# Conditioned layer: retention, S5 state space, gated mixing, squared-ReLU MLP

A Trainium2 kernel in Tile, and a series of changes to it. Each change is traced through the code, then its result is given.

The kernel runs one layer over four super blocks of 512 prompt tokens, with 64 sample tokens carried along in super block `SS`. Weights stream by DMA into `raw` tiles, and ScalarE and GpSimd split each into a `whi` and `wlo` pair, so that TensorE forms each product from high and low parts in PSUM. Side work such as norms, S5 steps and outputs is written as Python generators, which `spawn` starts and `tick` advances between weight chunks. Large activations live in sixteen "u" slots, scratch in the "w2" and "w4" pools, and matmul results in the "pd" and "pm" banks. Tile orders conflicting accesses from the code order and gives each tile its slot at its first write.

## The inputs

The reference program's inputs, by name, type and shape:

~~~text
x_prompt: float32 [1, 2048, 1024]
x_sample: float32 [8, 8, 1024]
c_prompt: float32 [1, 1024]
c_sample: float32 [8, 1024]
state_ret: float32 [1, 8, 4, 128, 128]
state_ssm_re: float32 [1, 8, 32, 64]
state_ssm_im: float32 [1, 8, 32, 64]
w_ada: float32 [1, 1024, 6144]
b_ada: float32 [1, 6144]
norm1_g: float32 [1, 1024]
norm2_g: float32 [1, 1024]
w_in: float32 [1, 1024, 4608]
ssm_lambda_re: float32 [1, 32, 64]
ssm_lambda_im: float32 [1, 32, 64]
ssm_log_dt: float32 [1, 32]
ssm_b_re: float32 [1, 32, 64, 16]
ssm_b_im: float32 [1, 32, 64, 16]
ssm_c_re: float32 [1, 32, 16, 64]
ssm_c_im: float32 [1, 32, 16, 64]
ssm_d: float32 [1, 32, 16]
w_glu: float32 [1, 512, 512]
w_br: float32 [1, 512, 1024]
w_bs: float32 [1, 512, 1024]
w_out: float32 [1, 1024, 1024]
w_up: float32 [1, 1024, 4096]
w_down: float32 [1, 4096, 1024]
norm_f_g: float32 [1024]
~~~

## The kernel

This version passes the check below. Parts that the changes do not touch are left out, as marked.

~~~python
import math
from contextlib import ExitStack
import numpy as np
import concourse.bass as bass
import concourse.tile as tile
from concourse import mybir
from concourse._compat import with_exitstack
F32 = mybir.dt.float32
F32R = mybir.dt.float32r
I32 = mybir.dt.int32
AF = mybir.ActivationFunctionType
ALU = mybir.AluOpType
AX = mybir.AxisListType
P = 128
D = 1024
SB = 512
NSB = 4
SS = 1
H = 4
G = 32
EPS = 1e-6
RING, RAW = 5, 2
ADA_W = 6 * D
SPLITS = dict(q=0, k=512, v=1024, g=1536, u=2048, gr0=2560, gr1=3072, gs0=3584, gs1=4096)
C_ID, C_MASK, C_VD, C_OD, C_OD2, C_G128 = 0, 128, 256, 260, 264, 268
C_SMASK, C_RC, C_RS, C_SVD, C_SOD, C_SOD2, C_G8, C_BM, C_N = 272, 336, 464, 592, 596, 600, 604, 608, 616
def _constants():
    f32 = np.float32
    inv = (10000.0 ** (-(np.arange(64) / 64.0))).astype(f32)
    gam = 1.0 - 2.0 ** (-5.0 - np.arange(H))
    sc = 128.0 ** -0.5
    c = np.zeros((P, C_N))
    c[:, C_ID:C_ID + P] = np.eye(P)
    r = np.arange(P)
    tau = 8 * (r % 16) + r // 16
    c[:, C_MASK:C_MASK + P] = tau[None, :] >= tau[:, None]
    c[:, C_VD:C_VD + H] = gam[None] ** (-(tau[:, None] + 1.0)) * sc
    c[:, C_OD:C_OD + H] = 2.0 * gam[None] ** (tau[:, None] + 1.0)
    c[:, C_OD2:C_OD2 + H] = gam[None] ** (2.0 * (tau[:, None] + 1.0)) / 128.0
    c[:, C_G128:C_G128 + H] = gam[None] ** 128.0
    r = np.arange(64)
    t, b = r // 8, r % 8
    c[:64, C_SMASK:C_SMASK + 64] = (b[None, :] == b[:, None]) & (t[None, :] >= t[:, None])
    ang = ((16384 + t).astype(f32)[:, None] * inv[None]).astype(np.float64)
    c[:64, C_RC:C_RC + 64] = c[:64, C_RC + 64:C_RC + P] = np.cos(ang)
    c[:64, C_RS:C_RS + 64] = -np.sin(ang)
    c[:64, C_RS + 64:C_RS + P] = np.sin(ang)
    c[:64, C_SVD:C_SVD + H] = gam[None] ** (-(t[:, None] + 1.0)) * sc
    c[:64, C_SOD:C_SOD + H] = 2.0 * gam[None] ** (t[:, None] + 1.0)
    c[:64, C_SOD2:C_SOD2 + H] = gam[None] ** (2.0 * (t[:, None] + 1.0)) / 128.0
    c[:, C_G8:C_G8 + H] = gam[None] ** 8.0
    c[:64, C_BM:C_BM + 8] = b[:, None] == np.arange(8)[None]
    rot = np.zeros((NSB, P, 2, SB))
    pos = np.arange(SB)
    tok = 128 * (pos // 128) + 8 * (pos % 16) + pos % 128 // 16
    for s in range(NSB):
        ang = ((s * SB + tok).astype(f32)[None, :] * inv[:, None]).astype(np.float64)
        rot[s, :64, 0] = rot[s, 64:, 0] = np.cos(ang)
        rot[s, :64, 1] = np.sin(ang)
        rot[s, 64:, 1] = -np.sin(ang)
    return c.astype(f32), rot.astype(f32)
def raw_ap(t, offset, ap):
    return bass.AP(tensor=t.tensor, offset=t.offset + offset, ap=ap)
class Layer:
    def __init__(self, tc, es, i, o):
        self.tc, self.nc, self.i, self.o = tc, tc.nc, i, o
        pool = lambda name, bufs, **k: es.enter_context(tc.tile_pool(name=name, bufs=bufs, **k))
        self.const = pool("const", 1)
        self.up = pool("units", 16)
        self.ring = pool("ring", RING)
        self.raw = pool("raw", RAW)
        self.w2 = pool("w2", 6)
        self.w4 = pool("w4", 2)
        self.sm = pool("sm", 12)
        self.dram = pool("dram", 1, space=bass.MemoryType.DRAM)
        self.pd = pool("pd", 4, space=bass.MemoryType.PSUM)
        self.pm = pool("pm", 4, space=bass.MemoryType.PSUM)
        self.fillers = []
    def unit(self, name, dt=F32, shape=(P, 4, 512)):
        return self.up.tile(list(shape), dt, tag="u", name=name)
    def work(self, name, shape, dt=F32):
        n = int(np.prod(shape[1:]))
        assert n <= 1024
        if n <= 512:
            return self.w2.tile(list(shape), dt, tag="w2", name=name)
        return self.w4.tile(list(shape), dt, tag="w4", name=name)
    def small(self, name, n, p=P):
        return self.sm.tile([p, n], F32, tag="s", name=name)
    def bank(self, name, shape):
        return self.pm.tile(list(shape), F32, tag="pm", name=name)
    def spawn(self, gen, wait=0):
        f = [gen, wait]
        self.fillers.append(f)
        if not wait:
            self.step(f)
        return f
    def step(self, f):
        try:
            f[1] = next(f[0]) or 1
        except StopIteration:
            self.fillers.remove(f)
    def tick(self):
        for f in list(self.fillers):
            f[1] -= 1
            if f[1] <= 0:
                self.step(f)
    def finish(self, *fs):
        while any(f in self.fillers for f in fs):
            self.tick()
# ... lines 110 to 128 left out
    def plan(self, names):
        self.names = list(names)
        self.stream = [(n, v) for n in names for v in self.views(n)]
        self.fetched, self.split, self.used = 0, 0, 0
        self.rawq, self.wq = {}, {}
        self.at = 0
    def fetch(self):
        if self.fetched < len(self.stream):
            t = self.raw.tile([P, 2, 512], F32, name="wraw")
            self.nc.sync.dma_start(t, self.stream[self.fetched][1])
            self.rawq[self.fetched] = t
            self.fetched += 1
    def refill(self):
        nc = self.nc
        if self.split < len(self.stream):
            raw = self.rawq.pop(self.split)
            hi = self.ring.tile([P, 2, 512], F32R, name="whi")
            lo = self.ring.tile([P, 2, 512], F32R, name="wlo")
            nc.scalar.activation(hi, raw, AF.Copy)
            nc.gpsimd.tensor_sub(lo, raw, hi)
            self.wq[self.split] = (hi, lo)
            self.split += 1
        self.fetch()
    def weight(self, name):
        assert self.stream[self.used][0] == name, (self.stream[self.used][0], name)
        self.used += 1
        return self.wq.pop(self.used - 1)
    def block(self, name, kind, src, evac=None, sample=None, order="k"):
# ... lines 157 to 161 left out
        if order != "jd":
            banks = [self.pd.tile([P, 512], F32, tag="pd", name=f"pd_{name}") for _ in range(4)] if kind else []
            sb = self.bank(f"ps_{name}", [P, 512]) if sample else None
        def products(k, j, w, kk, cols):
            hi, lo = w
            if kind == "T":
# ... lines 168 to 174 left out
            for z, (a, b) in enumerate(mm):
                nc.tensor.matmul(banks[j][:, cols], a, b, start=(k == 0 and z == 0),
                                 stop=(k == nk - 1 and z == 2))
        def sample_products(k, w, kk):
            st = sample[0](k)
            m = st.shape[-1]
            for z in range(2):
                nc.tensor.matmul(sb[:m], st, w[z][:, kk], start=(k == 0 and z == 0),
                                 stop=(k == nk - 1 and z == 1))
# ... lines 184 to 213 left out
        if order == "jd":
            ws += [self.weight(name[:3] + "b") for _ in range(2)]
            self.at += 1
            for j in range(4):
                for d in range(2):
                    bk = self.pd.tile([P, 512], F32, tag="pd", name=f"pd_{name}")
# ... lines 220 to 264 left out
        if sample:
            for u in range(nu):
                for kk in range(2):
                    sample_products(2 * u + kk, ws[u], kk)
                self.tick()
                self.refill()
            self.spawn(sample[1](sb))
    def rsqrt(self, v, n, p=P):
        nc = self.nc
        y = self.small("y", n, p)
        t = self.small("t", n, p)
        nc.vector.tensor_scalar(y.bitcast(I32), v.bitcast(I32), -0.5, 1597463007.0, op0=ALU.mult, op1=ALU.add)
        for _ in range(3):
            nc.vector.tensor_mul(t, v, y)
            nc.vector.tensor_mul(t, t, y)
            nc.vector.tensor_scalar(t, t, -0.5, 1.5, op0=ALU.mult, op1=ALU.add)
            nc.vector.tensor_mul(y, y, t)
        return y
    def row_rstd(self, x, p=P):
        nc = self.nc
        ss = self.small("ss", 2, p)
        for h in range(2):
            junk = self.work("junk", [p, 512])
            nc.scalar.activation(junk, x[:, 512 * h:512 * h + 512], AF.Square, accum_out=ss[:, h:h + 1])
        yield 1
        v = self.small("v", 1, p)
        nc.vector.tensor_scalar(v, ss[:, 0:1], ss[:, 1:2], 1.0 / D, op0=ALU.add, op1=ALU.mult)
        nc.vector.tensor_scalar(v, v, EPS, None, op0=ALU.add)
        return self.rsqrt(v, 1, p)
    def now(self, gen):
        while True:
            try:
                next(gen)
            except StopIteration as e:
                return e.value
    def norm_t(self, x, s, b, hh, hl, j, xn=None):
        nc = self.nc
        r = yield from self.row_rstd(x)
        if xn is None:
            xn = self.work("xn", [P, D])
        nc.vector.tensor_scalar(xn, x, r, None, op0=ALU.mult)
        yield 2
        pts = []
        for q in range(2):
            pt = self.bank("pt", [P, 4, P])
            for a in range(4):
                k = 4 * q + a
                nc.tensor.transpose(pt[:, a], xn[:, k * P:k * P + P], self.ident)
            pts.append(pt)
        yield 1
        for q in range(2):
            self.norm_out(pts[q], q, s, b, hh, hl, j)
            yield 1
    def norm_out(self, pt, q, s, b, hh, hl, j):
        nc = self.nc
        m = self.work("m", [P, 4, P])
        for a in range(4):
            k = 4 * q + a
            nc.vector.tensor_scalar(m[:, a], pt[:, a], s[:, k:k + 1], b[:, k:k + 1], op0=ALU.mult, op1=ALU.add)
        c = slice(j * P, j * P + P)
        nc.scalar.activation(hh[q][:, :, c], m, AF.Copy)
        nc.gpsimd.tensor_sub(hl[q][:, :, c], m, hh[q][:, :, c])
    def norm_sample(self, x, s, b, st):
        nc = self.nc
        r = yield from self.row_rstd(x, 64)
        xn = self.work("xn", [64, D])
        nc.vector.tensor_scalar(xn, x, r, None, op0=ALU.mult)
        yield 2
        pt = self.bank("pt", [P, 8, 8, 8])
        for k in range(8):
            nc.tensor.transpose(pt[:, k], xn[:, k * P:k * P + P], self.ident[:64, :64])
        yield 1
        m = self.work("m", [P, 8, 8, 8])
        nc.vector.tensor_mul(m, pt, s[:, :, None, 1:9].to_broadcast([P, 8, 8, 8]))
        nc.vector.tensor_add(m, m, b[:, :, None, 1:9].to_broadcast([P, 8, 8, 8]))
        self.split_sample(st, m.rearrange("p k t b -> p k (t b)"))
    def split_sample(self, st, m):
        nc = self.nc
        nc.scalar.activation(st[:, :, 0:64], m, AF.Copy)
        nc.vector.tensor_sub(st[:, :, 64:P], m, st[:, :, 0:64])
    def sample_t(self, x, n, name):
        pt = self.bank(name, [P, n, 64])
        for k in range(n):
            self.nc.tensor.transpose(pt[:, k], x[:, k * P:k * P + P], self.ident[:64, :64])
        return pt
    def sample_sum(self, sb):
        t = self.work("st", [64, 512])
        self.nc.scalar.activation(t, sb[64:P], AF.Copy)
        self.nc.vector.tensor_add(t, t, sb[0:64])
        return t
    def setup(self):
        nc, i = self.nc, self.i
        cst = self.const
        V = nc.vector
        dma = nc.sync.dma_start
        self.c = c = cst.tile([P, C_N], F32, name="cpk")
# ... lines 361 to 363 left out
        dma(c, i["cpk"])
        self.ident = c[:, C_ID:C_ID + P]
        self.mask = c[:, C_MASK:C_MASK + P]
        self.modd = self.dram.tile([9, ADA_W], F32, name="modd")
        self.usc = self.dram.tile([512, 512], F32, name="usc")
        self.usc2 = self.dram.tile([512, 64], F32, name="usc2")
        self.ysc = self.dram.tile([512, 512], F32, name="ysc")
        self.ysc2 = self.dram.tile([512, 64], F32, name="ysc2")
        self.s5c = self.dram.tile([8, P, 2048], F32, name="s5c")
        self.modT = cst.tile([P, 48, 9], F32, name="modT")
        self.s1 = cst.tile([P, 8, 9], F32, name="s1")
        self.s2 = cst.tile([P, 8, 9], F32, name="s2")
        self.gT = cst.tile([P, 2, 8], F32, name="gT")
        self.R = cst.tile([P, H, P], F32, name="R")
        self.cT = cst.tile([P, 8, 41], F32R, name="cT")
        s5 = self.s5_setup()
        next(s5)
        gn = self.work("gn", [16, P])
        dma(gn[0:8], i["norm1_g"].rearrange("o (k p) -> (o k) p", p=P))
        dma(gn[8:16], i["norm2_g"].rearrange("o (k p) -> (o k) p", p=P))
        wa = [self.unit("wa") for _ in range(8)]
        wv = i["w_ada"][0].rearrange("(k p) n -> p k n", p=P)
        def load(n):
            for a in range(2):
                dma(wa[2 * n + a], wv[:, 4 * a:4 * a + 4, 512 * n:512 * n + 512])
        load(0)
        ba = self.unit("ba", shape=(9, 2048))
        dma(ba, raw_ap(i["b_ada"], 0, [[0, 9], [1, 2048]]))
        load(1)
        xu = [self.unit("x0", shape=(P, 2, D)) for _ in range(2)]
        for j in range(2):
            self.x_rows(xu[0][:, j], 0, j)
        load(2)
        load(3)
        for j in range(2, 4):
            self.x_rows(xu[1][:, j - 2], 0, j)
        for _ in range(RAW):
            self.fetch()
        th = self.work("th", [9, D])
        nc.scalar.activation(th, cc, AF.Tanh, scale=0.5)
        V.scalar_tensor_tensor(th, th, 1.0, cc, op0=ALU.add, op1=ALU.mult)
        V.tensor_scalar(th, th, 0.5, None, op0=ALU.mult)
        pt = self.bank("pt", [P, 8, 9])
        for k in range(8):
            nc.tensor.transpose(pt[:, k], th[:, k * P:k * P + P], self.ident[:9, :9])
        pg = self.bank("pg", [P, 16])
        nc.tensor.transpose(pg, gn, self.ident[:16, :16])
        z = self.work("z", [P, 8, 41])
        V.memset(z, 0.0)
        V.tensor_copy(self.cT, z)
        V.tensor_copy(z[:, :, 0:9], pt)
        nc.scalar.activation(self.cT[:, :, 0:9], z[:, :, 0:9], AF.Copy)
        V.tensor_sub(self.cT[:, :, 32:41], z[:, :, 0:9], self.cT[:, :, 0:9])
        V.tensor_copy(self.gT.rearrange("p a k -> p (a k)"), pg)
        V.memset(self.R, 0.0)
        for _ in range(4):
            next(s5)
        self.hh = [self.unit("hh", F32R) for _ in range(2)]
        self.hl = [self.unit("hl", F32R) for _ in range(2)]
        s, bs = self.s1[:, :, 0], self.modT[:, 0:8, 0]
        pts = {}
        for n in range(4):
            pa = self.pd.tile([P, 512], F32, tag="pd", name=f"ps_ada{n}")
            for k in range(8):
                nc.tensor.matmul(pa[:9], z[:, k, 0:9], wa[2 * n + k // 4][:, k % 4], start=(k == 0), stop=(k == 7))
            if n in (1, 2):
                j = n - 1
                x = xu[0][:, j]
                r = self.now(self.row_rstd(x))
                V.tensor_scalar(x, x, r, None, op0=ALU.mult)
                for q in range(2):
                    pts[j, q] = self.bank("pt", [P, 4, P])
                    for a in range(4):
                        k = 4 * q + a
                        nc.tensor.transpose(pts[j, q][:, a], x[:, k * P:k * P + P], self.ident)
            self.mod_out(n, pa[0:9], ba[:, 512 * n:512 * n + 512])
            if n == 3:
                self.scales(n)
            elif n == 0:
                next(s5)
            else:
                next(s5)
        for j in range(2):
            for q in range(2):
                self.norm_out(pts[j, q], q, s, bs, self.hh, self.hl, j)
        for _ in range(RING):
            self.refill()
        for j in range(2, 4):
            self.spawn(self.norm_t(xu[1][:, j - 2], s, bs, self.hh, self.hl, j, xu[1][:, j - 2]))
        self.late_setup = s5
    def mod_out(self, n, p, bias):
        nc = self.nc
        t = self.work("mt", [9, 512])
        nc.vector.tensor_add(t, p, bias)
        if n in (4, 5, 10, 11):
            nc.sync.dma_start(self.modd[:, 512 * n:512 * n + 512], t)
        pt = self.pd.tile([P, 4, 9], F32, tag="pd", name="ptm")
        for a in range(4):
            nc.tensor.transpose(pt[:, a], t[:, a * P:a * P + P], self.ident[:9, :9])
        nc.vector.tensor_copy(self.modT[:, 4 * n:4 * n + 4], pt)
    def scales(self, n):
        V = self.nc.vector
        s, o, g = (self.s1, 8, 0) if n == 3 else (self.s2, 32, 1)
        V.tensor_scalar(s, self.modT[:, o:o + 8], 1.0, None, op0=ALU.add)
        V.tensor_mul(s, s, self.gT[:, g, :, None].to_broadcast([P, 8, 9]))
    def ada(self, n):
        nc, i = self.nc, self.i
        def evac(sb):
            t = self.work("mt", [9, 512])
            bi = self.work("bi", [9, 512])
            nc.sync.dma_start(bi, raw_ap(i["b_ada"], 512 * n, [[0, 9], [1, 512]]))
            nc.scalar.activation(t, sb[32:41], AF.Copy)
            yield 2
            nc.vector.tensor_add(t, t, bi)
            nc.vector.tensor_add(t, t, sb[0:9])
            if n in (4, 5, 10, 11):
                nc.sync.dma_start(self.modd[:, 512 * n:512 * n + 512], t)
            yield 1
            pt = self.bank("pt", [P, 4, 9])
            for a in range(4):
                nc.tensor.transpose(pt[:, a], t[:, a * P:a * P + P], self.ident[:9, :9])
            yield 1
            nc.vector.tensor_copy(self.modT[:, 4 * n:4 * n + 4], pt)
            if n == 9:
                self.scales(n)
        self.block(f"ada{n}", None, None, sample=(lambda k: self.cT[:, k], evac))
    def mod_row(self, t, n, p=P):
        if p == P:
            src = raw_ap(self.modd, n * D, [[0, P], [1, D]])
        else:
            src = raw_ap(self.modd, ADA_W + n * D, [[0, 8], [ADA_W, 8], [1, D]])
        self.nc.sync.dma_start(t, src)
    def s5_setup(self):
        nc, i = self.nc, self.i
        cst = self.const
        V = nc.vector
        self.cs5 = cs5 = cst.tile([P, 5, G], F32, name="cs5")
        self.carry = cst.tile([P, G], F32, name="carry")
        self.g0 = cst.tile([P, G], F32, name="g0")
        W = self.unit("s5w", shape=(P, 32, 64))
        cnt = [0]
        def new():
            cnt[0] += 1
            return W[:, cnt[0] - 1]
# ... lines 508 to 522 left out
        dcol = cst.tile([P, G], F32, name="dcol")
# ... lines 524 to 659 left out
        yield
        Ca = self.unit("s5ca", shape=(P, G, 64))
        Sa = self.unit("s5sa", shape=(P, G, 64))
        tm = [self.unit("s5tm", shape=(P, 2, G, 32)) for _ in range(2)]
        V.memset(Ca[:, :, 0], 1.0)
        V.memset(Sa[:, :, 0], 0.0)
        V.tensor_copy(Ca[:, :, 1], co[:, G:])
        V.tensor_copy(Sa[:, :, 1], s[:, G:])
        er, ei = r, z
        for n in (2, 4, 8, 16, 32):
            e1r, e1i = Ca[:, :, n // 2], Sa[:, :, n // 2]
            q1, q2 = t1[:, :, 0], t2[:, :, 0]
            V.tensor_mul(q1, e1r, e1r)
            V.tensor_mul(q2, e1i, e1i)
            V.tensor_sub(er[:, 0:G], q1, q2)
            V.scalar_tensor_tensor(ei[:, 0:G], e1r, 2.0, e1i, op0=ALU.mult, op1=ALU.mult)
            sh = [P, G, n]
            b0, b1 = er[:, 0:G, None].to_broadcast(sh), ei[:, 0:G, None].to_broadcast(sh)
            for eng, m, x0, x1, op, dst in ((V, tm[0], b0, b1, ALU.subtract, Ca), (nc.gpsimd, tm[1], b1, b0, ALU.add, Sa)):
                q1, q2 = m[:, 0, :, 0:n], m[:, 1, :, 0:n]
                eng.tensor_tensor(q1, Ca[:, :, 0:n], x0, op=ALU.mult)
                eng.tensor_tensor(q2, Sa[:, :, 0:n], x1, op=ALU.mult)
                eng.tensor_tensor(dst[:, :, n:2 * n], q1, q2, op=op)
        V.tensor_scalar(Sa[0:64], Sa[0:64], -1.0, None, op0=ALU.mult)
        yield
        for st in range(8):
            g4 = slice(4 * st, 4 * st + 4)
            pk = self.unit("s5pk", shape=(P, 2048))
            bx = self.unit("s5bx", shape=(P, 2048))
            bp = bx[:, 0:960].rearrange("p (g e) -> p g e", g=4)
            bt, bu = (bx[:, a:a + 512].rearrange("p (g e m) -> p g e m", g=4, m=16) for a in (1024, 1536))
            w1 = pk[:, 0:512].rearrange("p (g q) -> p g q", g=4)
            m1 = pk[:, 512:1024].rearrange("p (g t m) -> p g t m", g=4, m=16)
            kk = pk[:, 1024:1536].rearrange("p (g q) -> p g q", g=4)
            sh = [P, 4, 8, 16]
            bv = bp[:, :, 0:P].rearrange("p g (e m) -> p g e m", m=16)
            nc.gpsimd.memset(bp[:, :, P:240], 0.0)
            V.tensor_mul(bv, Bb[:, g4, None, :].to_broadcast(sh), vr[:, g4, :, None].to_broadcast(sh))
            V.tensor_mul(bt, Bs[:, g4, None, :].to_broadcast(sh), vs[:, g4, :, None].to_broadcast(sh))
            V.tensor_add(bv, bv, bt)
            nc.gpsimd.tensor_mul(m1, Cn[:, g4, None, :].to_broadcast(sh), pr[:, g4, :, None].to_broadcast(sh))
            nc.gpsimd.tensor_mul(bu, Cs[:, g4, None, :].to_broadcast(sh), pi[:, g4, :, None].to_broadcast(sh))
            nc.gpsimd.tensor_sub(m1, m1, bu)
            nc.scalar.activation(pk[:, 1536:1792].rearrange("p (g c) -> p g c", g=4), Ca[:, g4], AF.Copy)
            nc.scalar.activation(pk[:, 1792:2048].rearrange("p (g c) -> p g c", g=4), Sa[:, g4], AF.Copy)
            yield 2
            pw1 = self.bank("pw1", [P, 4, P])
            for g in range(4):
                nc.tensor.transpose(pw1[:, g], bp[:, g, 0:P], self.ident)
            pk1 = self.bank("pk1", [P, 4, P])
            for g in range(4):
                for t in range(8):
                    nc.tensor.matmul(pk1[:, g, 16 * t:16 * t + 16], bp[:, g, 112 - 16 * t:240 - 16 * t],
                                     Cn[:, 4 * st + g], start=True, stop=True)
            yield 1
            nc.scalar.activation(w1, pw1, AF.Copy)
            for g in range(4):
                V.scalar_tensor_tensor(kk[:, g], self.ident, dcol[:, 4 * st + g:4 * st + g + 1], pk1[:, g],
                                       op0=ALU.mult, op1=ALU.add)
            nc.sync.dma_start(self.s5c[st], pk)
            yield 1
    def s5(self, b, pace=6):
        nc = self.nc
        V = nc.vector
        smp = b == SS
        W = 72 if smp else 64
        cs5 = self.cs5
        usrc = self.usc.rearrange("(g m) (s c) -> s m g c", m=16, s=8)
        ydst = self.ysc.rearrange("(g m) (s c) -> s m g c", m=16, s=8)
        if smp:
# ... lines 730 to 733 left out
            XS = hs[:, 256:512].rearrange("p (g b) -> p g b", b=8)
# ... lines 735 to 738 left out
            yield 4
            ph = self.bank("ph", [P, 2, P])
            for a in range(2):
                nc.tensor.transpose(ph[:, a], sv[:, a].rearrange("q h p -> q (h p)"), self.ident)
            yield 1
            V.tensor_copy(hs[:, 0:256], ph.rearrange("p a q -> p (a q)"))
        def step(st, UT):
            st4 = st % 4
            g0 = 4 * st
            g4 = slice(g0, g0 + 4)
            pk = self.unit("s5p", shape=(P, 2048))
            nc.sync.dma_start(pk, self.s5c[st])
            w1, m1, kk = (pk[:, 512 * a:512 * a + 512].rearrange("p (g q) -> p g q", g=4) for a in range(3))
            C, S = (pk[:, 1536 + 256 * a:1792 + 256 * a].rearrange("p (g c) -> p g c", g=4) for a in range(2))
            yield 4
            px = self.bank("px", [P, 4, W])
            for g in range(4):
                nc.tensor.matmul(px[:, g], w1[:, g], UT[:, 4 * st4 + g], start=True, stop=True)
            yield 1
            tp = self.unit("s5t", shape=(P, 2048))
            t1, t2, Gt = (tp[:, 256 * a:256 * a + 256].rearrange("p (g c) -> p g c", g=4) for a in range(3))
            Hp, q = (tp[:, 768 + 288 * a:768 + 288 * a + 4 * W].rearrange("p (g c) -> p g c", g=4) for a in range(2))
            Y = UT[:, 4 * st4:4 * st4 + 4]
            X = px[:, :, 0:64]
# ... lines 763 to 765 left out
            if smp:
                V.tensor_copy(XS[:, g4], px[:, :, 64:72])
            V.tensor_add(t1, t1, t2)
            for g in range(4):
                V.tensor_tensor_scan(Gt[:, g], cs5[:, 0, g0 + g:g0 + g + 1].to_broadcast([P, 64]), t1[:, g],
                                     self.g0[:, g0 + g:g0 + g + 1], op0=ALU.mult, op1=ALU.add)
            yield 2
            V.tensor_copy(Hp[:, :, 0], self.carry[:, g4])
            V.tensor_mul(t1, Gt, C)
            V.tensor_mul(t2[0:64], Gt[64:P], S[64:P])
            V.tensor_mul(t2[64:P], Gt[0:64], S[0:64])
            V.tensor_sub(Hp[:, :, 1:64], t1[:, :, 0:63], t2[:, :, 0:63])
            V.tensor_sub(self.carry[:, g4], t1[:, :, 63], t2[:, :, 63])
            if smp:
                V.tensor_copy(Hp[:, :, 64:72], H0[:, g4])
            yield 2
            py = self.bank("py", [P, 4, W])
            for g in range(4):
                nc.tensor.matmul(py[:, g], kk[:, g], UT[:, 4 * st4 + g], start=True, stop=False)
                nc.tensor.matmul(py[:, g], m1[:, g], Hp[:, g], start=False, stop=True)
            yield 1
            nc.scalar.activation(q, py, AF.Square)
            V.tensor_scalar(q, q, 0.044715, 1.0, op0=ALU.mult, op1=ALU.add)
            V.tensor_mul(q, q, py)
            nc.scalar.activation(q, q, AF.Tanh, scale=math.sqrt(2.0 / math.pi))
            yield 1
            V.scalar_tensor_tensor(Y, q, 1.0, py, op0=ALU.add, op1=ALU.mult)
        UT = []
# ... lines 794 to 847 left out
    def retention(self, b, q, k, v, g, rh, rl):
        nc = self.nc
        V = nc.vector
        c = self.c
        sp = lambda t, n: t[:, n * P:n * P + P]
        def chunk(n):
            R = self.R
# ... lines 855 to 901 left out
    def head_rstd(self, sq, od, od2, p):
        V = self.nc.vector
        ms = self.small("ms", H, p)
        V.tensor_reduce(ms, sq[:p], axis=AX.X, op=ALU.add)
        V.tensor_mul(ms, ms, od2)
        V.tensor_scalar(ms, ms, EPS, None, op0=ALU.add)
        f = self.rsqrt(ms, H, p)
        V.tensor_mul(f, f, od)
        return f
    def retention_sample(self, z, st):
        nc = self.nc
        V = nc.vector
# ... lines 914 to 944 left out
        rts = {}
        def load(b):
            rts[b] = self.work("rt", [P, 2, H, P])
            nc.sync.dma_start(rts[b][:, 0], self.i["state_ret"][0, b].rearrange("h d e -> d h e"))
# ... lines 949 to 968 left out
        for h in range(H):
            nc.tensor.matmul(po[:, h], ib[:, h], vn[:, h], start=True, stop=False)
            nc.tensor.matmul(po[:, h], iT[:, h], self.ident, start=False, stop=True)
        yield 1
        nc.scalar.activation(t, po, AF.Square)
        f = self.head_rstd(t, c[:, C_SOD:C_SOD + H], c[:, C_SOD2:C_SOD2 + H], 64)
        V.tensor_mul(o, po, f[:, :, None].to_broadcast([64, H, P]))
        V.tensor_mul(o, o, gn)
        yield 3
        pt = self.sample_t(qk[:64, 1024:1536], H, "prs")
        yield 1
        self.split_sample(st, pt)
    def x_rows(self, t, b, j):
        src = raw_ap(self.i["x_prompt"], (b * SB + P * j) * D, [[D, 8], [8 * D, 16], [1, D]])
        return self.nc.sync.dma_start(t, src)
    def xs_rows(self, t):
        self.nc.sync.dma_start(t, raw_ap(self.i["x_sample"], 0, [[D, 8], [8 * D, 8], [1, D]]))
    def ln1(self, b):
        self.hh = [self.unit("hh", F32R) for _ in range(2)]
        self.hl = [self.unit("hl", F32R) for _ in range(2)]
        xu = [self.unit("xu", shape=(P, 2, D)) for _ in range(2)]
        for j in range(4):
            self.x_rows(xu[j // 2][:, j % 2], b, j)
        if b == SS:
            self.hS = self.unit("hS", F32R, shape=(P, 8, P))
            xs = self.unit("xs", shape=(64, D))
            self.xs_rows(xs)
        yield 4
        fs = []
        for j in range(4):
            fs.append(self.spawn(self.norm_t(xu[j // 2][:, j % 2], self.s1[:, :, 0], self.modT[:, 0:8, 0],
                                             self.hh, self.hl, j, xu[j // 2][:, j % 2])))
            yield 6
        if b == SS:
            fs.append(self.spawn(self.norm_sample(xs, self.s1, self.modT[:, 0:8], self.hS)))
        while any(f in self.fillers for f in fs):
            yield 1
    def run(self):
# ... lines 1007 to 1018 left out
                    names += [f"dn{g - 1}a", f"dn{g - 1}b"]
        self.plan(names)
        self.setup()
        late = iter(range(4, 12))
        for b in range(NSB):
            self.super_block(b, late)
        self.finish(*self.fillers)
    def super_block(self, b, late):
        nc = self.nc
        V = nc.vector
        c = self.c
        smp = b == SS
        hh, hl = self.hh, self.hl
        srcT = lambda h, l: (lambda k, j: (h[k // 4][:, k % 4], l[k // 4][:, k % 4]))
        srcN = lambda h, l: (lambda k, j: (h[k // 4][:, k % 4, j * P:j * P + P], l[k // 4][:, k % 4, j * P:j * P + P]))
        def more_ada():
            if b == 0:
                n = next(late, None)
                if n is not None:
                    self.ada(n)
        S = lambda st, ev: (lambda k: st[:, k], ev) if smp else None
        hS = zS = None
        if smp:
            hS = self.hS
            zS = self.unit("zS", shape=(64, 4, 512))
            gaS = self.dram.tile([64, 4, 512], F32, name="gaS")
        def ev_u(j, p):
            t = self.work("ue", [P, 512])
            nc.scalar.activation(t.rearrange("p (s n c) -> p n s c", s=8, n=4),
                                 p.rearrange("p (n s c) -> p n s c", s=8, n=4), AF.Copy)
            nc.sync.dma_start(self.usc[j * P:j * P + P], t)
        def ev_us(sb):
            t = self.sample_sum(sb)
            yield 2
            pt = self.sample_t(t, 4, "pus")
            yield 1
            t2 = self.work("ust", [P, 4, 64])
            V.tensor_copy(t2, pt)
            nc.sync.dma_start(self.usc2.rearrange("(f p) n -> p f n", p=P), t2)
# ... lines 1058 to 1066 left out
        def ev_rot(dst):
            def f(j, p):
                t = self.work("rt2", [P, 512])
                V.tensor_mul(dst[:, j], p, rot[:, 0])
                V.tensor_mul(t[0:64], p[64:P], rot[64:P, 1])
                V.tensor_mul(t[64:P], p[0:64], rot[0:64, 1])
                nc.gpsimd.tensor_add(dst[:, j], dst[:, j], t)
            return f
        def ev_z(a):
            def f(sb):
                t = self.sample_sum(sb)
                if a < 3:
                    V.tensor_copy(zS[:, a], t)
                else:
                    nc.scalar.activation(zS[:, a], t, AF.Tanh, scale=0.5)
                    V.scalar_tensor_tensor(zS[:, a], zS[:, a], 1.0, t, op0=ALU.add, op1=ALU.mult)
                return
                yield
            return f
# ... lines 1086 to 1093 left out
        def ev_v(j, p):
            V.tensor_mul(vU[:, j].rearrange("p (h e) -> p h e", h=H), p.rearrange("p (h e) -> p h e", h=H),
                         c[:, C_VD:C_VD + H, None].to_broadcast([P, H, P]))
        def ev_g(j, p):
            nc.scalar.activation(gU[:, j], p, AF.Tanh, scale=0.5)
            V.scalar_tensor_tensor(gU[:, j], gU[:, j], 1.0, p, op0=ALU.add, op1=ALU.mult)
# ... lines 1100 to 1112 left out
        def ev_gate(n):
            def f(j, p):
                nc.scalar.activation(gate[n][:, j], p, AF.Tanh, scale=0.5)
            return f
        def ev_gS(a):
            def f(sb):
                t = self.sample_sum(sb)
                nc.scalar.activation(t, t, AF.Tanh, scale=0.5)
                nc.sync.dma_start(gaS[:, a], t)
                return
                yield
            return f
# ... lines 1125 to 1146 left out
        def ev_glu(j, p):
            t = self.work("tg", [P, 512])
            nc.scalar.activation(t, p, AF.Tanh, scale=0.25)
            V.scalar_tensor_tensor(t, t, 1.0, gw[:, j], op0=ALU.add, op1=ALU.mult)
            nc.scalar.activation(sh[:, j], t, AF.Copy)
            nc.gpsimd.tensor_sub(sl[:, j], t, sh[:, j])
        def ev_gluS(sb):
            t = self.sample_sum(sb)
            nc.scalar.activation(t, t, AF.Tanh, scale=0.25)
            yield 2
            pt = self.sample_t(t, 4, "pgs")
            yield 1
            V.scalar_tensor_tensor(gws, pt, 1.0, gws, op0=ALU.add, op1=ALU.mult)
            self.split_sample(smS, gws)
        one = lambda h, l: (lambda k, j: (h[:, k], l[:, k]))
        self.block("glu", "T", one(gh, gl), ev_glu, S(geS, ev_gluS))
        def ev_br(d):
            def f(j, p):
                V.scalar_tensor_tensor(gate[f"gr{d}"][:, j], gate[f"gr{d}"][:, j], 1.0, p, op0=ALU.add, op1=ALU.mult)
            return f
# ... lines 1167 to 1191 left out
        def ev_bs(d):
            def f(j, p):
                t = self.work("tb", [P, 512])
                V.scalar_tensor_tensor(t, gate[f"gs{d}"][:, j], 1.0, p, op0=ALU.add, op1=ALU.mult)
                V.tensor_add(t, t, gate[f"gr{d}"][:, j])
                nc.scalar.activation(mh[d][:, j], t, AF.Copy)
                nc.gpsimd.tensor_sub(ml[d][:, j], t, mh[d][:, j])
            return f
# ... lines 1200 to 1209 left out
        def ev_wo(d):
            def f(j, p):
                t = self.work("tw", [P, 512])
                e = slice(512 * d, 512 * d + 512)
                x = x1[j // 2][:, j % 2]
                V.scalar_tensor_tensor(t, p, 0.125, gt1[:, e], op0=ALU.mult, op1=ALU.mult)
                V.tensor_add(x[:, e], x[:, e], t)
                if d:
                    self.spawn(self.norm_t(x, self.s2[:, :, 0], self.modT[:, 24:32, 0], h2h, h2l, j))
            return f
# ... lines 1220 to 1227 left out
        def ev_woS(d):
            def f(sb):
                t = self.sample_sum(sb)
                e = slice(512 * d, 512 * d + 512)
                V.scalar_tensor_tensor(t, t, 0.125, g1S[:, e], op0=ALU.mult, op1=ALU.mult)
                V.tensor_add(x1S[:, e], x1S[:, e], t)
                if d:
                    yield from self.norm_sample(x1S, self.s2, self.modT[:, 24:32], h2S)
            return f
# ... lines 1237 to 1240 left out
        def ev_up(g):
            def f(j, p):
                t, t2 = self.work("tu", [P, 512]), self.work("tv", [P, 512])
                nc.scalar.activation(t, p, AF.Relu)
                V.tensor_mul(t2, t, p)
                nc.scalar.activation(act[g][0][:, j], t2, AF.Copy)
                nc.gpsimd.tensor_sub(act[g][1][:, j], t2, act[g][0][:, j])
            return f
        def ev_upS(g):
            def f(sb):
                t = self.sample_sum(sb)
                V.scalar_tensor_tensor(t, t, 0.0, t, op0=ALU.max, op1=ALU.mult)
                yield 2
                pt = self.sample_t(t, 4, "pas")
                yield 1
                self.split_sample(actS[g], pt)
            return f
        def ev_dn(g, d=None):
            def f(j, p, d=d):
                a = acc[j // 2][:, j % 2, 512 * d:512 * d + 512]
                if g == 0:
                    nc.scalar.activation(a, p, AF.Copy)
                else:
                    V.tensor_add(a, a, p)
                if g == 7 and d == 1:
                    self.spawn(self.output(b, j, acc[j // 2][:, j % 2], x1[j // 2][:, j % 2], gt2))
            return f
        def ev_dnS(g, d=None):
            def f(sb, d=d):
                t = self.sample_sum(sb)
                a = accS[:, 512 * d:512 * d + 512]
                if g == 0:
                    V.tensor_copy(a, t)
                else:
                    V.tensor_add(a, a, t)
                if g == 7 and d == 1:
                    yield from self.output_sample(accS, x1S)
                return
                yield
# ... lines 1280 to 1282 left out
        for g in range(9):
# ... lines 1284 to 1296 left out
            if g > 0:
                if acc is None:
                    acc = [self.unit("acc", shape=(P, 2, D)) for _ in range(2)]
                ah, al = act[g - 1]
                sa = lambda k, j, ah=ah, al=al: (ah[:, k, j * P:j * P + P], al[:, k, j * P:j * P + P])
                ss = lambda k, a=actS.get(g - 1): a[:, k]
                if g == 8:
                    self.block("dn7a", "N", sa, ev_dn(7), (ss, ev_dnS(7)) if smp else None, order="jd")
                    break
                for d in range(2):
                    self.block(f"dn{g - 1}{'ab'[d]}", "N", sa, ev_dn(g - 1, d), S(None, None) and (ss, ev_dnS(g - 1, d)))
        if nxt:
            self.finish(nxt)
    def output(self, b, j, acc, x1, gt2):
        nc = self.nc
        nc.vector.tensor_mul(acc, acc, gt2[:, 0])
        yield 1
        nc.gpsimd.tensor_add(acc, acc, x1)
        yield 2
        r = yield from self.row_rstd(acc)
        yield 1
        nc.vector.scalar_tensor_tensor(acc, acc, r, gt2[:, 1], op0=ALU.mult, op1=ALU.mult)
        nc.sync.dma_start(raw_ap(self.o[0], (b * SB + P * j) * D, [[D, 8], [8 * D, 16], [1, D]]), acc)
    def output_sample(self, acc, x1):
        nc = self.nc
        t = self.unit("fS", shape=(64, 2, D))
        self.mod_row(t[:, 0], 5, 64)
        nc.sync.dma_start(t[:, 1], raw_ap(self.i["norm_f_g"], 0, [[0, 64], [1, D]]))
        yield 3
        nc.vector.tensor_mul(acc, acc, t[:, 0])
        yield 1
        nc.gpsimd.tensor_add(acc, acc, x1)
        yield 2
        r = yield from self.row_rstd(acc, 64)
        yield 1
        nc.vector.scalar_tensor_tensor(acc, acc, r, t[:, 1], op0=ALU.mult, op1=ALU.mult)
        nc.sync.dma_start(raw_ap(self.o[1], 0, [[D, 8], [8 * D, 8], [1, D]]), acc)
@with_exitstack
def tile_layer(ctx, tc, ins, outs):
    k = Layer(tc, ctx, ins, outs)
    k.run()
_INS = ['x_prompt', 'x_sample', 'c_prompt', 'c_sample', 'state_ret', 'state_ssm_re', 'state_ssm_im', 'w_ada', 'b_ada',
        'norm1_g', 'norm2_g', 'w_in', 'ssm_lambda_re', 'ssm_lambda_im', 'ssm_log_dt', 'ssm_b_re', 'ssm_b_im',
        'ssm_c_re', 'ssm_c_im', 'ssm_d', 'w_glu', 'w_br', 'w_bs', 'w_out', 'w_up', 'w_down', 'norm_f_g']
_OUTS = [((1, 2048, 1024), 'float32'), ((8, 8, 1024), 'float32'), ((1, 1, 4, 128, 128), 'float32'),
         ((1, 1, 32, 64), 'float32'), ((1, 1, 32, 64), 'float32'), ((1, 8, 4, 128, 128), 'float32'),
         ((1, 8, 32, 64), 'float32'), ((1, 8, 32, 64), 'float32')]
def _build(arrays_by_name):
    import concourse.bacc as _bacc
    nc = _bacc.Bacc("TRN2", target_bir_lowering=False, num_devices=1)
    arrays, ins, outs = {}, {}, []
    for name, a in arrays_by_name.items():
        arrays[f"in_{name}_dram"] = a
        ins[name] = nc.dram_tensor(f"in_{name}_dram", a.shape, mybir.dt.from_np(a.dtype), kind="ExternalInput").ap()
    for i, (shape, dtype) in enumerate(_OUTS):
        outs.append(nc.dram_tensor(f"out_{i}_dram", shape, mybir.dt.from_np(np.dtype(dtype)), kind="ExternalOutput").ap())
    with tile.TileContext(nc) as tc:
        tile_layer(tc, ins, outs)
    return nc, arrays
def kernel(**inputs):
    from concourse.bass_utils import run_bass_kernel_spmd as _run
    a = {name: np.ascontiguousarray(inputs[name]) for name in _INS}
    a["cpk"], a["rot"] = _constants()
    nc, arrays = _build(a)
    r = _run(nc, [arrays], core_ids=[0])
    return tuple(r.results[0][f"out_{i}_dram"] for i in range(len(_OUTS)))
~~~

## The check

Each version is built for the chip and then run in the instruction-level simulator with its race detector on. The run must end, and the outputs must be finite and agree with the reference within bounds. A version can fail by a data race (a PSUM bank conflict among them), a semaphore race, a deadlock, NaN or inf, wrong values, a read of memory that it has not written, or a refusal by the build. The simulator fills memory that was never written with NaN and refuses most reads of bytes that still belong to an earlier tile. Tile gives a tile its slot at its first write; tiles of one tag take their slots in the order in which the code first writes them, while other ready work may be reordered; a deadlock over slots is found when the kernel is built.

## Change 1, to the kernel above

~~~diff
--- before.py
+++ after.py
@@ -449,7 +449,7 @@
         for _ in range(RING):
             self.refill()
         for j in range(2, 4):
-            self.spawn(self.norm_t(xu[1][:, j - 2], s, bs, self.hh, self.hl, j, xu[1][:, j - 2]))
+            self.spawn(self.norm_t(xu[1][:, j - 2], s, bs, self.hh, self.hl, j))
         self.late_setup = s5
     def mod_out(self, n, p, bias):
         nc = self.nc
@@ -991,7 +991,7 @@
             self.x_rows(xu[j // 2][:, j % 2], b, j)
         if b == SS:
             self.hS = self.unit("hS", F32R, shape=(P, 8, P))
-            xs = self.unit("xs", shape=(64, D))
+            xs = self.work("xs", [64, D])
             self.xs_rows(xs)
         yield 4
         fs = []
~~~

The two norm_t generators spawned in setup now take xn from the w4 pool instead of normalizing xu[1] in place, and ln1's xs moves from a unit tile to a w4 tile. Two things are to be checked: whether w4's two slots serve xs, xn and the pool's other tiles in first-write order without a circular wait, and whether xs stays intact until norm_sample's last read of it.

`work` sends a tile of more than 512 columns to "w4", which has two slots. In setup `th` is such a tile, and its last readers, the eight transposes into `pt`, precede the two spawns. The two new `xn` tiles take both slots. Each is freed by eight transposes into two "pm" banks, which `norm_out` drains through a "w2" tile into `hh` and `hl`. No step of that drain asks for "w4".

In `ln1` the four `norm_t` calls pass `xu` as `xn`, so `xs` takes one slot and `norm_sample`'s `xn` the other. A `norm_t` from `ev_wo` also claims an `xn`, but its transposes never read `xs` and free the slot unaided. `rt` belongs to `retention_sample`, which works on `zS`, a tile of the super block that starts from the finished `self.hS`. No circle closes.

`xs` is written once, by `xs_rows`. Its readers are two `AF.Square` activations and `nc.vector.tensor_scalar(xn, x, r, None, op0=ALU.mult)`, which writes a separate tile. Tile releases `xs` after these accesses, and the transposes read `xn`.

Verdict: it passes the check.

Result: the version passed the check.

## Change 2, to the kernel above

~~~diff
--- before.py
+++ after.py
@@ -463,9 +463,10 @@
         nc.vector.tensor_copy(self.modT[:, 4 * n:4 * n + 4], pt)
     def scales(self, n):
         V = self.nc.vector
-        s, o, g = (self.s1, 8, 0) if n == 3 else (self.s2, 32, 1)
-        V.tensor_scalar(s, self.modT[:, o:o + 8], 1.0, None, op0=ALU.add)
-        V.tensor_mul(s, s, self.gT[:, g, :, None].to_broadcast([P, 8, 9]))
+        s, g = (self.s1, 0) if n < 4 else (self.s2, 1)
+        k = slice(4 * (n % 2), 4 * (n % 2) + 4)
+        V.tensor_scalar(s[:, k], self.modT[:, 4 * n:4 * n + 4], 1.0, None, op0=ALU.add)
+        V.tensor_mul(s[:, k], s[:, k], self.gT[:, g, k, None].to_broadcast([P, 4, 9]))
     def ada(self, n):
         nc, i = self.nc, self.i
         def evac(sb):
~~~

The change makes scales(n) compute four of the eight chunks of s1 or s2 per call, picked by n, instead of all eight at once. Two things are to be checked: whether the calls to scales between them write all eight chunks of s1 and s2 before norm_out and norm_sample read them, and whether modT[:, 4 * n:4 * n + 4] and gT[:, g, k] match the chunks named by k.

`scales` has two callers: setup under `if n == 3:` and `ada`'s `evac` under `if n == 9:`. For n = 3 the expression `4 * (n % 2)` is 4, so both vector instructions write `s1[:, 4:8]`. For n = 9 it is 4 again, and they write `s2[:, 4:8]`. Chunks 0 to 3 need an even n, which neither guard lets through, so `s1[:, 0:4]` and `s2[:, 0:4]` stay unwritten.

The chunks that are written match. For n = 3 they take `modT[:, 12:16]` and gains 4 to 7 of row 0 in `gT`; for n = 9 they take `modT[:, 36:40]` and gains 4 to 7 of row 1.

After its loop over n, setup calls `norm_out` with `s = self.s1[:, :, 0]`. At j = 0, q = 0, a = 0 the index k is 0, and the `tensor_scalar` takes `s[:, 0:1]` as its scale, from a column of `s1` never written. The hole in `s2` is read only by norms spawned inside a super block, after setup, so `s1` is met first.

Verdict: it reads memory that it has not written, or goes out of bounds.

Result: the version read memory that it had not written, or went out of bounds.

~~~text
RuntimeError: Attempt to read data for sbuf tensor s1_96 (id: 9) accessed memory that's uninitialized
~~~

## Change 3, to the kernel above

~~~diff
--- before.py
+++ after.py
@@ -22,8 +22,8 @@
 RING, RAW = 5, 2
 ADA_W = 6 * D
 SPLITS = dict(q=0, k=512, v=1024, g=1536, u=2048, gr0=2560, gr1=3072, gs0=3584, gs1=4096)
-C_ID, C_MASK, C_VD, C_OD, C_OD2, C_G128 = 0, 128, 256, 260, 264, 268
-C_SMASK, C_RC, C_RS, C_SVD, C_SOD, C_SOD2, C_G8, C_BM, C_N = 272, 336, 464, 592, 596, 600, 604, 608, 616
+C_ID, C_MASK, C_VD, C_OD, C_OD2, C_G128 = 0, 240, 368, 372, 376, 380
+C_SMASK, C_RC, C_RS, C_SVD, C_SOD, C_SOD2, C_G8, C_BM, C_L0, C_N = 384, 448, 576, 704, 708, 712, 716, 720, 728, 744
 def _constants():
     f32 = np.float32
     inv = (10000.0 ** (-(np.arange(64) / 64.0))).astype(f32)
~~~

The change moves every field of the constant pack after C_ID to a higher column, leaves columns 128 to 239 unassigned, and adds a 16-column field C_L0. Two things are to be checked: whether each field's width ends at or before the next field's offset and within C_N, and whether every reader of c and the shapes of c and cpk follow the new names.

The assignments in `_constants` give the widths: 128 for `C_ID`, `C_MASK`, `C_RC` and `C_RS`, 64 for `C_SMASK`, 8 for `C_BM`, and H = 4 for the eight decay fields. `C_ID` ends at 128, below 240. From there 240 + 128 = 368, and steps of four give 372, 376, 380 and 384. Then 384 + 64 = 448, 448 + 128 = 576 and 576 + 128 = 704, followed by 708, 712, 716 and 720. Finally 720 + 8 = 728 and 728 + 16 = 744, which is `C_N`. Every sum is the next offset, so no field overwrites another.

The readers `self.ident`, `self.mask`, `ev_v` and the `head_rstd` call in `retention_sample` slice `c` by name plus width, and the host fills the array by the same module names. The shape follows too: `np.zeros((P, C_N))`, `cst.tile([P, C_N], F32, name="cpk")`, and a DRAM tensor made from `a.shape`. `dma(c, i["cpk"])` therefore moves 744 columns on both sides. Columns 128 to 239 and 728 to 743 arrive as zeros, so the whole tile is written.

Verdict: it passes the check.

Result: the version passed the check.

## Change 4, on top of change 3

~~~diff
--- before.py
+++ after.py
@@ -682,42 +682,54 @@
                 eng.tensor_tensor(dst[:, :, n:2 * n], q1, q2, op=op)
         V.tensor_scalar(Sa[0:64], Sa[0:64], -1.0, None, op0=ALU.mult)
         yield
+        for a, t in ((1536, Ca), (1792, Sa)):
+            nc.sync.dma_start(self.s5c.rearrange("s p n -> p s n")[:, :, a:a + 256],
+                              t.rearrange("p (s g) c -> p s (g c)", s=8))
+        k0 = pw[:, 1536:2048].rearrange("p (g m) -> p g m", m=16)
+        V.tensor_mul(k0, self.c[:, None, C_L0:C_L0 + 16].to_broadcast(bsh), dcol[:, :, None].to_broadcast(bsh))
+        yield 2
+        sh = [P, 4, 8, 16]
         for st in range(8):
             g4 = slice(4 * st, 4 * st + 4)
-            pk = self.unit("s5pk", shape=(P, 2048))
-            bx = self.unit("s5bx", shape=(P, 2048))
-            bp = bx[:, 0:960].rearrange("p (g e) -> p g e", g=4)
-            bt, bu = (bx[:, a:a + 512].rearrange("p (g e m) -> p g e m", g=4, m=16) for a in (1024, 1536))
-            w1 = pk[:, 0:512].rearrange("p (g q) -> p g q", g=4)
-            m1 = pk[:, 512:1024].rearrange("p (g t m) -> p g t m", g=4, m=16)
-            kk = pk[:, 1024:1536].rearrange("p (g q) -> p g q", g=4)
-            sh = [P, 4, 8, 16]
-            bv = bp[:, :, 0:P].rearrange("p g (e m) -> p g e m", m=16)
-            nc.gpsimd.memset(bp[:, :, P:240], 0.0)
+            if st % 2 == 0:
+                pk = self.unit("s5pk", shape=(P, 2, 2, 4, P))
+            bx = self.unit("s5bx", shape=(P, 4, 512))
+            bv, bt, bu, bw = (bx[:, a].rearrange("p (g e m) -> p g e m", g=4, m=16) for a in range(4))
+            w1 = pk[:, st % 2, 0]
+            m1 = pk[:, st % 2, 1].rearrange("p g (t m) -> p g t m", m=16)
             V.tensor_mul(bv, Bb[:, g4, None, :].to_broadcast(sh), vr[:, g4, :, None].to_broadcast(sh))
-            V.tensor_mul(bt, Bs[:, g4, None, :].to_broadcast(sh), vs[:, g4, :, None].to_broadcast(sh))
+            nc.gpsimd.tensor_mul(bt, Bs[:, g4, None, :].to_broadcast(sh), vs[:, g4, :, None].to_broadcast(sh))
+            nc.gpsimd.tensor_mul(m1, Cn[:, g4, None, :].to_broadcast(sh), pr[:, g4, :, None].to_broadcast(sh))
+            V.tensor_mul(bu, Cs[:, g4, None, :].to_broadcast(sh), pi[:, g4, :, None].to_broadcast(sh))
+            yield 1
             V.tensor_add(bv, bv, bt)
-            nc.gpsimd.tensor_mul(m1, Cn[:, g4, None, :].to_broadcast(sh), pr[:, g4, :, None].to_broadcast(sh))
-            nc.gpsimd.tensor_mul(bu, Cs[:, g4, None, :].to_broadcast(sh), pi[:, g4, :, None].to_broadcast(sh))
             nc.gpsimd.tensor_sub(m1, m1, bu)
-            nc.scalar.activation(pk[:, 1536:1792].rearrange("p (g c) -> p g c", g=4), Ca[:, g4], AF.Copy)
-            nc.scalar.activation(pk[:, 1792:2048].rearrange("p (g c) -> p g c", g=4), Sa[:, g4], AF.Copy)
             yield 2
             pw1 = self.bank("pw1", [P, 4, P])
+            pk0 = self.bank("pk0", [P, 4, 16])
             for g in range(4):
-                nc.tensor.transpose(pw1[:, g], bp[:, g, 0:P], self.ident)
-            pk1 = self.bank("pk1", [P, 4, P])
-            for g in range(4):
+                b1 = bx[:, 0, g * P:g * P + P]
+                nc.tensor.transpose(pw1[:, g], b1, self.ident)
+                nc.tensor.matmul(pk0[:, g], b1, Cn[:, 4 * st + g], start=True, stop=True)
+            yield 1
+            nc.scalar.activation(w1, pw1, AF.Copy)
+            V.tensor_add(k0[:, g4], k0[:, g4], pk0)
+            if st % 2:
+                nc.sync.dma_start(self.s5c[st - 1:st + 1, :, 0:1024].rearrange("s p n -> p s n"),
+                                  pk.rearrange("p s a g q -> p s (a g q)"))
+            yield 1
+            if st % 4 == 3:
+                h = st // 4
+                kk = self.unit("s5kk", shape=(P, 4, 4, 8, 16))
                 for t in range(8):
-                    nc.tensor.matmul(pk1[:, g, 16 * t:16 * t + 16], bp[:, g, 112 - 16 * t:240 - 16 * t],
-                                     Cn[:, 4 * st + g], start=True, stop=True)
-            yield 1
-            nc.scalar.activation(w1, pw1, AF.Copy)
-            for g in range(4):
-                V.scalar_tensor_tensor(kk[:, g], self.ident, dcol[:, 4 * st + g:4 * st + g + 1], pk1[:, g],
-                                       op0=ALU.mult, op1=ALU.add)
-            nc.sync.dma_start(self.s5c[st], pk)
-            yield 1
+                    pt = self.bank("pk1", [P, 256])
+                    nc.tensor.matmul(pt, self.c[:, C_ID + 16 * (7 - t):C_ID + 16 * (7 - t) + P],
+                                     k0[:, 16 * h:16 * h + 16].rearrange("p g m -> p (g m)"), start=True, stop=True)
+                    nc.scalar.activation(kk.rearrange("p s g t m -> p (s g) t m")[:, :, t],
+                                         pt.rearrange("p (g m) -> p g m", m=16), AF.Copy)
+                    yield 1
+                nc.sync.dma_start(self.s5c[4 * h:4 * h + 4, :, 1024:1536].rearrange("s p n -> p s n"),
+                                  kk.rearrange("p s g t m -> p s (g t m)"))
     def s5(self, b, pace=6):
         nc = self.nc
         V = nc.vector
~~~

The s5 setup now computes one 16-column product k0 per group, expands it into kk by matmuls against shifted slices of the identity columns, and stores s5c in separate column ranges. Two things are to be checked: whether the C_L0 columns of cpk hold the pattern that puts dcol into k0, and whether the columns from C_ID + P up to C_MASK are zero as the shifted slices require.

`_constants` starts from `c = np.zeros((P, C_N))`, and its last assignment to `c` fills `C_BM:C_BM + 8`. Columns 728 to 743, the field `C_L0`, are zero in all 128 rows. The `V.tensor_mul` that starts `k0` multiplies `dcol` by these zeros, so every element of `k0` begins at 0. Afterwards `k0` gains only `pk0`. The diff also removes the `scalar_tensor_tensor` that added `self.ident` times `dcol` into `kk`, so `dcol` no longer reaches `kk`.

The shifted slices are sound. The Trainium skill's TensorE page states that a matmul computes `lhsT.T @ rhs`, so row q of `pt` is row q + 16 * (7 - t) of `k0`, or zero where that row number passes 127. At t = 0 the slice covers columns 112 to 239, and 128 to 239 lie below `C_MASK` = 240 and are zero.

In `step`, `py` sums `kk` against `UT` and `m1` against `Hp`. The direct term carried by `dcol` is missing, so `Y` is wrong for prompt and sample columns, and both layer outputs with it. `Gt` and `carry` come from `w1`, so the states stay right.

Verdict: it gives wrong values.

Result: the version gave wrong values.

~~~text
output 0 (1, 2048, 1024): relative error 5.488e-01 (under 2e-2 is asked for); farthest at (0, 1173, 281): 1.6651527881622314 for -17.0772647857666
output 1 (8, 8, 1024): relative error 5.399e-01 (under 2e-2 is asked for); farthest at (6, 3, 952): 20.433435440063477 for 5.58873987197876
output 2 (1, 1, 4, 128, 128): relative error 9.480e-07 (under 2e-2 is asked for); farthest at (0, 0, 3, 124, 46): -42.19062423706055 for -42.19047164916992
output 3 (1, 1, 32, 64): relative error 1.129e-05 (under 2e-2 is asked for); farthest at (0, 0, 6, 18): -1.012102723121643 for -1.0120707750320435
output 4 (1, 1, 32, 64): relative error 1.218e-05 (under 2e-2 is asked for); farthest at (0, 0, 25, 16): 1.453397512435913 for 1.4533299207687378
[cut]
~~~

## Change 5, to the kernel above

~~~diff
--- before.py
+++ after.py
@@ -386,19 +386,19 @@
         def load(n):
             for a in range(2):
                 dma(wa[2 * n + a], wv[:, 4 * a:4 * a + 4, 512 * n:512 * n + 512])
+        xu = [self.unit("x0", shape=(P, 2, D)) for _ in range(2)]
+        ba = self.unit("ba", shape=(9, 2048))
         load(0)
-        ba = self.unit("ba", shape=(9, 2048))
+        self.x_rows(xu[0][:, 0], 0, 0)
         dma(ba, raw_ap(i["b_ada"], 0, [[0, 9], [1, 2048]]))
-        load(1)
-        xu = [self.unit("x0", shape=(P, 2, D)) for _ in range(2)]
-        for j in range(2):
-            self.x_rows(xu[0][:, j], 0, j)
+        self.x_rows(xu[0][:, 1], 0, 1)
         load(2)
-        load(3)
         for j in range(2, 4):
             self.x_rows(xu[1][:, j - 2], 0, j)
-        for _ in range(RAW):
-            self.fetch()
+        self.fetch()
+        load(1)
+        self.fetch()
+        load(3)
         th = self.work("th", [9, D])
         nc.scalar.activation(th, cc, AF.Tanh, scale=0.5)
         V.scalar_tensor_tensor(th, th, 1.0, cc, op0=ALU.add, op1=ALU.mult)
~~~

The change reorders setup's loads, so that x rows and load(2) come before load(1), and the two weight fetches are placed around load(1). Two things are to be checked: whether the new first-write order of wa, xu and ba gives each a "u" slot without a circular wait, and whether RAW fetches still fill rawq in stream order before the first refill.

Between `next(s5)` and `th`, setup first-writes eleven "u" tiles. The new order is wa[0], wa[1], xu[0], ba, wa[4], wa[5], xu[1], wa[2], wa[3], wa[6], wa[7]. Each first write is a load from DRAM, so none reads another of the eleven, and all their readers come after `th`. The same eleven tiles are thus held together whatever their order. The reorder changes neither the "u" tiles first written before the eleven nor those first written after them, and with the three of the first `s5` step the eleven make 14 of sixteen, so they need none of that step's slots, as in the passing kernel. `s5_setup` takes only `self`, and `wa`, `ba` and `xu` are locals of setup, so that step's readers cannot read them. No new circle closes.

The four `load` calls, the four row loads and the load of `ba` all precede the loop over n. Tile makes each reader wait for the full completion count, which the Trainium skill's DMA page gives as the proof that data has landed.

`fetch` uses index `self.fetched`, which `plan` sets to 0. Two calls fill `rawq[0]` and `rawq[1]` in the two `raw` slots, and `load(1)` touches neither. The first `refill`, after the loop, pops index `self.split` = 0.

Verdict: it passes the check.

Result: the version passed the check.
